# A change to a kernel

A Trainium2 kernel in raw Bass. Each change is traced through the code before it is run; then its result is given, and at the end why.

## The inputs

From the reference program:

~~~python
D_MODEL = 1024
BATCH = 1
SEQ = 512
DEPTH = 2
GRID_W = 64
CTX_LEN = 256
HEAD_DIM = 64
ATT_HEADS = (D_MODEL // 2) // HEAD_DIM
ATT_KV_HEADS = ATT_HEADS // 4
ATT_GROUP = ATT_HEADS // ATT_KV_HEADS
ATT_WIDTH = ATT_HEADS * HEAD_DIM
KV_WIDTH = ATT_KV_HEADS * HEAD_DIM
WINDOW = 128
BLOCK = 128
ROPE_BASE = 10000.0
RWKV_HEADS = (D_MODEL // 2) // HEAD_DIM
RWKV_WIDTH = RWKV_HEADS * HEAD_DIM
DECAY_LORA = 64
ICLR_LORA = 64
GATE_LORA = 128
MLP_HIDDEN = 4 * D_MODEL
N_EVEN = (DEPTH + 1) // 2
N_ODD = DEPTH // 2
NORM_EPS = 1e-6
GN_EPS = 64e-5
ATT_SPLITS = (ATT_WIDTH, KV_WIDTH, KV_WIDTH)
RWKV_SPLITS = (RWKV_WIDTH, RWKV_WIDTH, RWKV_WIDTH, DECAY_LORA, DECAY_LORA, ICLR_LORA, ICLR_LORA, GATE_LORA)
ATT_IN_WIDTH = ATT_WIDTH + 2 * KV_WIDTH
RWKV_IN_WIDTH = 3 * RWKV_WIDTH + 2 * DECAY_LORA + 2 * ICLR_LORA + GATE_LORA
AB_IN_WIDTH = ATT_IN_WIDTH + RWKV_IN_WIDTH
MIX_WIDTH = ATT_WIDTH + RWKV_WIDTH
F32 = jnp.float32
_drawn_inputs = setup_inputs
def setup_inputs(seed: int = 0) -> dict:
    key = jax.random.key(seed)
    ks = jax.random.split(key, 26)
    D = D_MODEL
    def nrm(k, shape, s):
        return jax.random.normal(k, shape, F32) * s
    return {
        'x': nrm(ks[0], (BATCH, SEQ, D), 1.0),
        'c': nrm(ks[1], (BATCH, D), 1.0),
        'ctx': nrm(ks[2], (BATCH, CTX_LEN, D), 1.0),
        'c_ctx': nrm(ks[3], (D,), 1.0),
        'mod_w': nrm(ks[4], (DEPTH, D, 6 * D), 0.5 * D ** -0.5),
        'mod_b': nrm(ks[5], (DEPTH, 6 * D), 0.02),
        'norm_g': 1.0 + nrm(ks[6], (DEPTH, 4, D), 0.02),
        'mlp_w1': nrm(ks[7], (DEPTH, D, MLP_HIDDEN), D ** -0.5),
        'mlp_w2': nrm(ks[8], (DEPTH, MLP_HIDDEN, D), MLP_HIDDEN ** -0.5),
        'ab_w_in': nrm(ks[9], (N_EVEN, D, AB_IN_WIDTH), D ** -0.5),
        'ab_w_out': nrm(ks[10], (N_EVEN, MIX_WIDTH, D), MIX_WIDTH ** -0.5),
        'att_sink': nrm(ks[11], (N_EVEN, ATT_HEADS), 0.5),
        'rwkv_mu': jax.random.uniform(ks[12], (N_EVEN, RWKV_IN_WIDTH), F32, 0.0, 1.0),
        'rwkv_w0': nrm(ks[13], (N_EVEN, 2, RWKV_WIDTH), 0.5),
        'rwkv_w2': nrm(ks[14], (N_EVEN, 2, DECAY_LORA, RWKV_WIDTH), 0.5 * DECAY_LORA ** -0.5),
        'rwkv_a0': nrm(ks[15], (N_EVEN, 2, RWKV_WIDTH), 0.5),
        'rwkv_a2': nrm(ks[16], (N_EVEN, 2, ICLR_LORA, RWKV_WIDTH), 0.5 * ICLR_LORA ** -0.5),
        'rwkv_g2': nrm(ks[17], (N_EVEN, GATE_LORA, RWKV_WIDTH), GATE_LORA ** -0.5),
        'rwkv_kk': 0.85 + nrm(ks[18], (N_EVEN, RWKV_WIDTH), 0.05),
        'rwkv_ka': 1.0 + nrm(ks[19], (N_EVEN, RWKV_WIDTH), 0.05),
        'rwkv_rk': nrm(ks[20], (N_EVEN, RWKV_HEADS, HEAD_DIM), 0.1),
        'rwkv_ln_w': 1.0 + nrm(ks[21], (N_EVEN, RWKV_WIDTH), 0.02),
        'rwkv_ln_b': nrm(ks[22], (N_EVEN, RWKV_WIDTH), 0.02),
        'conv_w_in': nrm(ks[23], (N_ODD, D, 3 * D), D ** -0.5),
        'conv_w': nrm(ks[24], (N_ODD, 3, D), 3.0 ** -0.5),
        'conv_w_out': nrm(ks[25], (N_ODD, D, D), D ** -0.5),
    }
def setup_inputs(seed=0):
    import zlib
    import numpy as np
    out = dict(_drawn_inputs(seed))
    spreads = {}
    factors = {'norm_g': 2.715,
     'att_sink': 64.0,
     'rwkv_w2': 2.894,
     'rwkv_kk': 61.21,
     'rwkv_ka': 2.758,
     'rwkv_ln_w': 38.814,
     'rwkv_ln_b': 34.924}
    for name, (base, spread) in spreads.items():
        noise = np.random.default_rng([zlib.crc32(name.encode()), seed]).standard_normal(out[name].shape)
        drawn = base * np.exp(spread * noise) if base else spread * noise
        out[name] = __import__('jax').numpy.asarray(drawn.astype(out[name].dtype))
    for name, factor in factors.items():
        out[name] = (out[name] * factor).astype(out[name].dtype)
    return out
~~~

## The kernel

This version passes the check below. Parts that the changes do not touch are left out, as marked.

~~~python
# ... lines 1 to 8 stand in the diff
    for name, n in table:
        out[name] = (at, n)
        at += n
    return out, at
def _constants(np, T, C, table):
# ... lines 14 to 24 left out
    out["cos"], out["sin"] = np.cos(ang), np.sin(ang)
    out["band_lo"] = np.where(c >= r, 0.0, -1e30)
# ... lines 27 to 35 stand in the diff
    from contextlib import ExitStack
    import concourse.bass as bass
# ... lines 38 to 40 left out
    MUL, ADD, SUB, MAX, MIN = ALU.mult, ALU.add, ALU.subtract, ALU.max, ALU.min
    P = 128
    T = A["x"].shape[2]
    C = A["ctx"].shape[2]
    KT = A["x"].shape[1]
    N = C + T
    D = KT * P
    EPS, GN_EPS = 1e-6, 64e-5
    DECAY = 0.6065306597126334
    HD = 64
    PAIRS = 4
    Q = 64
    G = 2 * N // P
    GD = N // P
# ... lines 55 to 67 left out
    def sb(stack, name, shape, dt=F32):
        return stack.enter_context(nc.sbuf_tensor(own(name), shape, dt))
# ... lines 70 to 96 left out
    def bank(i, lo=0, hi=512):
        return psum[i // 2][:, (i % 2) * 512 + lo:(i % 2) * 512 + hi]
    def K(name, lo=0, hi=None):
        a, n = cst_at[name]
        return cst[:, a + lo:a + (n if hi is None else hi)]
# ... lines 102 to 104 left out
    def R(name, lo=0, hi=None):
# ... lines 106 to 118 left out
        for _ in range(n):
            nc.tensor.matmul(out[:, 0:width], K("ones"), cst[:, 0:width], start=True, stop=True)
    TG = T // P
    def token_sums(pe, src, out, start, stop, groups=TG):
        for g in range(groups):
            last = nc.tensor.matmul(out[:, g:g + 1], src[:, g * P:(g + 1) * P], K("ones", 0, 1), start=start, stop=stop)
# ... lines 125 to 127 left out
            last = nc.tensor.matmul(out[:, g * P:(g + 1) * P], cols[:, g:g + 1].to_broadcast([P, P]), K("ident"),
                                    start=True, stop=True)
# ... lines 130 to 174 left out
    vT = mixed_in[:, 0:PAIRS * N].rearrange("p (a n) -> p a n", n=N)
    lora = mixed_in[:, PAIRS * N:(PAIRS + 2) * N].rearrange("p (a n) -> p a n", n=N)
    gT = mixed_in[:, (PAIRS + 2) * N:]
    lw = sb(mix, "lw", [P, PAIRS, 2, P])
# ... lines 179 to 185 left out
    both = ((lambda s, m: 2 * (2 * s + m), (C, N)), (lambda s, m: 2 * (2 * s + m) + 1, (0, C)))
# ... lines 187 to 198 left out
        S = sems(until_rwkv, "const_in", "x_in", "cst_in", "csig", "cs_ready", "eps_ready", "early_used", "rows_ready", "folded",
                 "mod_ready", "sq_ready", "sq_used", "acc_ready", "ssum_done", "total_ready", "root_ready", "inv_ready",
                 "rst_done", "hf_ready", "hs_ready", "hhi_ready", "h_even", "h_odd", "dve_chain")
# ... lines 202 to 356 left out
    xs = x[:].rearrange("p k t -> p (k t)")
    key_rot, key_swap, rope0, rope1 = xs[:, 0:N], xs[:, N:2 * N], xs[:, 3 * N:3 * N + T], xs[:, 3 * N + T:3 * N + 2 * T]
    vtok = xs[:, 2 * N:3 * N].rearrange("p (g c) -> p g c", c=P)
    neg_sink = small[:, 32:40]
# ... lines 361 to 367 stand in the diff
    NP = len(PIECES)
    LORA_BANK = (1, 2, 3, 4, 5, 6, 7, 1)
    sigma = [raw[kind][:].rearrange("p k m -> p (k m)")[:, 0:2 * N].rearrange("p (d n) -> p d n", d=2) for kind in range(2)]
# ... lines 371 to 385 stand in the diff
        return ((ap[:, 0:N], 0, N),) if d == 0 else ((ap[:, 0:C][:, ::-1], 0, C), (ap[:, C:N][:, ::-1], C, N))
    Q_AT, K_AT, SUM_AT, INV_AT = S_IN + 2, S_IN + 5, S_IN + 7, (S_IN + 8, S_IN + 9)
    with ExitStack() as st:
# ... lines 389 to 392 left out
        S = sems(until_rwkv, "csa_in", "later_in", "swap_in", "mus_ready", "pad_ready", "pad_used", "mixed", "rot_done", "roped",
                 "vt_done", "tanh_ready", "ksq_ready", "ksum_done", "kroot_ready", "kinv_ready", "kspread", "knormed", "dve_chain")
# ... lines 395 to 405 left out
        with nc.Block() as block:
# ... lines 407 to 422 left out
            def _(pe):
# ... lines 424 to 437 left out
                def lora_pieces():
                    pe.wait_ge(later_in, 16 * PAIRS)
                    pe.wait_ge(tile_free[(S_MOD - 2) % 2][1], nth(S_MOD - 2))
                    pe.wait_ge(tanh_ready, 1)
                    for i, (kind, seg, d) in enumerate(PIECES):
                        if i == 3:
                            pe.wait_ge(knormed, PAIRS)
                        if i == 4:
                            pe.wait_ge(mixed, 14)
                        if i == NP - 1:
                            pe.wait_ge(sig_ready, 1)
                        lo, hi = SEG[seg]
                        r = slice(d * HD, (d + 1) * HD)
                        nc.tensor.matmul(bank(LORA_BANK[i], 0, hi - lo), lw[r, 0, kind, :], lora[r, kind, lo:hi],
                                         start=True, stop=True).then_inc(lora_done, 1)
# ... lines 453 to 506 left out
            def _(act):
# ... lines 508 to 518 left out
                for n in range(S_IN, S_MOD):
# ... lines 520 to 522 left out
                    for m in range(2):
# ... lines 524 to 536 left out
                        else:
# ... lines 538 to 546 left out
                            for lo, hi in segs:
                                i = nc.scalar.activation(d[:, lo - first:hi - first], acc(n, m, lo, hi), ACT.Copy,
                                                         scale=mus[:, 0, j:j + 1])
# ... lines 550 to 561 left out
            def _(dve):
# ... lines 563 to 574 left out
                for j in range(15):
# ... lines 576 to 591 left out
                    if m or j == 14:
# ... lines 593 to 609 left out
                        if n == S_MOD - 2:
                            dve.wait_ge(sig_ready, 4)
                            for d in range(2):
                                nc.vector.tensor_tensor_scan(sigma[0][:, d], K("scan", 0, N), sigma[0][:, d], 0.0, MUL, ADD)\
# ... lines 614 to 617 left out
    AT_, BT, KTL = (sb(rw_sb, n, [P, 2, N]) for n in ("at", "bt", "kt"))
# ... lines 619 to 623 left out
    PC = sb(rw_sb, "PC", [P, 3, 2 * NCH])
# ... lines 625 to 631 stand in the diff
    msum = att_buf[:, NCSA:NCSA + TURNS * 256].rearrange("p (t m) -> p t m", m=256)
    with ExitStack() as st:
# ... lines 634 to 639 left out
        S = sems(until_rwkv, "s_done", "banded", "max_ready", "exp_ready", "pt_done", "pt_ready", "o_done", "o_ready", "ot_done",
                 "dve_chain")
# ... lines 642 to 644 left out
        def keys(b):
            return [j for j in (b - 1, b, b + 1) if 0 <= j < NQ]
# ... lines 647 to 652 left out
        with nc.Block() as block:
# ... lines 654 to 693 left out
            def _(act):
# ... lines 695 to 714 left out
                def exponentials(u):
                    i, b, h = units[u]
                    e = u % 4
                    act.wait_ge(max_ready, u + 1)
                    if u >= 2:
                        act.wait_ge(pt_done, u - 1)
                    if u >= 4:
                        act.wait_ge(o_ready, u - 3)
                    nc.scalar.activation(pr[u % 2][:, 0:width(u)], psum[u % 2][:, 0:width(u)], ACT.Exp,
                                         bias=nmx[:, e:e + 1], scale=HD ** -0.5,
                                         accum_out=rs[:, e:e + 1]).then_inc(exp_ready, 1)
                    nc.scalar.activation(es[:, e:e + 1], R("sink", 2 * i + h, 2 * i + h + 1), ACT.Exp,
                                         bias=nmx[:, e:e + 1], scale=1.0).then_inc(exp_ready, 1)
# ... lines 728 to 745 left out
            def _(pe):
                def scores(u):
# ... lines 748 to 754 left out
                    at = C + js[0] * P
# ... lines 756 to 790 left out
                        nc.tensor.transpose(transposed_at(u, 4), pr[u % 2][:, 4 * P:5 * P], K("ident"))\
# ... lines 792 to 798 left out
                        last = nc.tensor.transpose(bank(i, b * P, (b + 1) * P), oS[:, i, b, :], K("ident"))
                    last.then_inc(ot_done, 1)
            @block.vector
            def _(dve):
# ... lines 803 to 839 left out
                output(NU - 1)
# ... lines 841 to 851 stand in the diff
             ("LT", 1), ("MV", 0), ("RB", 0), ("MV", 1), ("RK", 0), ("b", 1), ("RB", 1), ("k", 0), ("RK", 1), ("k", 1))
    BY_ACT = ("a", "b", "k", "v", "MV")
    NACT = sum(kind in BY_ACT for kind, _ in ORDER)
# ... lines 855 to 866 stand in the diff
        m = ap.rearrange("p (m j) -> p m j", j=Q)
        return (m if d == 0 else m[:, ::-1, :]).rearrange("p (g c) j -> p c g j", c=2)
    with nc.Block() as block:
# ... lines 870 to 877 left out
        def _(pool):
            def modulation(n, t):
# ... lines 880 to 882 left out
                nc.gpsimd.tensor_tensor(r[:], r[:], cs[:, :, 0].unsqueeze(2).to_broadcast([P, KT, 256]), MUL)\
                    .then_inc(mprod_ready, 1)
                for i, w in enumerate((4, 2)):
                    pool.wait_ge(mprod_ready, 3 * b + i + 1)
                    nc.gpsimd.tensor_tensor(r[:, 0:w, :], r[:, 0:w, :], r[:, w:2 * w, :], ADD).then_inc(mprod_ready, 1)
                pool.wait_ge(mprod_ready, 3 * b + 3)
                nc.gpsimd.tensor_tensor(msum[:, t, :], r[:, 0, :], r[:, 1, :], ADD).then_inc(mod_used[n % 2], 1)
            def key_products(p):
                pool.wait_ge(sig_ready, NP * p + NP)
# ... lines 892 to 901 left out
            for p in range(PAIRS):
# ... lines 903 to 907 left out
                for t in range(TURNS):
# ... lines 909 to 922 stand in the diff
                                               src[:, g * P:(g + 1) * P], K("ident"))
                return last
            def products(i, d, kind):
# ... lines 926 to 941 stand in the diff
                                o, a, b = ring(i, h, at, at + Q)[half(c)], BT[r, d, t], RT[r, d, tr]
# ... lines 943 to 948 stand in the diff
                    for h in range(2):
                        for c in range(2):
                            for d in range(2):
                                at = (2 * (g - 3 * gg) + h) * Q
# ... lines 953 to 955 left out
            def chunk_matrices(p):
# ... lines 957 to 959 left out
                for i, (kind, d) in enumerate(ORDER):
                    if i >= 4:
                        pe.wait_ge(*evacuated(p, i - 4))
                    elif p:
                        pe.wait_ge(*((y0_ready, p), (am_ready, 2 * p), (g_ready, 2 * p - 1), (g_ready, 2 * p))[i])
                    else:
                        pe.wait_ge(sig_ready, NP)
# ... lines 967 to 970 left out
                    elif kind in ("a", "b", "k"):
                        last = token_major(i, {"a": AT_, "b": BT, "k": KTL}[kind][:, d, :])
                    elif kind == "MV":
                        if d == 0:
# ... lines 975 to 980 stand in the diff
                        last = products(i, d, kind)
# ... lines 982 to 1022 stand in the diff
                for d in range(2):
                    for h in range(2):
                        r = half(h)
                        z = GP[r, d, 0:Q] if s == 1 else Z[r, d, s - 2, :]
                        at = (2 * (s % 2) + d) * Q
# ... lines 1028 to 1040 left out
            def modulation(p):
                pe.wait_ge(bonus_ready, p + 1)
# ... lines 1043 to 1048 left out
            def bonus(p):
                pe.wait_ge(bs_ready, p + 1)
                if p < PAIRS - 1:
                    pe.wait_ge(sig_ready, NP * (p + 2))
                nc.tensor.matmul(bank(7), K("onesh"), bs[:], start=True, stop=True).then_inc(bonus_done, 1)
            def inverse(p):
# ... lines 1055 to 1087 stand in the diff
                            for c in range(2):
# ... lines 1089 to 1095 stand in the diff
                modulation(p)
                pe.wait_ge(ef_ready, 3 * p + 3)
                for d in range(2):
# ... lines 1099 to 1104 left out
                    last.then_inc(am_done, 1)
# ... lines 1106 to 1108 left out
                for g in range(GL):
                    for d in range(2):
                        for c in range(2):
                            for h in range(2):
                                at = (4 * d + g) * Q
                                last = nc.tensor.matmul(bank(6 + c, at, at + Q)[half(h)], EF[half(c), d, g + GC, h, 0, :],
                                                        RBT[half(c), d, g, h, :], start=True, stop=True)
                last.then_inc(rp_done, 1)
                for g in range(GL):
                    for d in range(2):
                        for c in range(2):
                            for h in range(2):
                                at = (4 * d + g) * Q
# ... lines 1122 to 1160 left out
        def _(act):
            def gate(p, i):
                kind, seg, d = PIECES[i]
                lo, hi = SEG[seg]
                act.wait_ge(lora_done, NP * p + i + 1)
# ... lines 1166 to 1172 stand in the diff
                nc.scalar.activation(Pp[:, d, :, 1:Q + 1], AT_[:, d, :].rearrange("p (n j) -> p n j", j=Q), ACT.Exp,
                                     scale=-DECAY).then_inc(decay_ready, 1)
                nc.scalar.activation(Pn[:, d, :], AT_[:, d, :], ACT.Exp, scale=DECAY).then_inc(decay_ready, 1)
            def keys(p):
                act.wait_ge(sig_ready, NP * p + NP)
                nc.scalar.activation(KTL[:], BT[:], ACT.Identity, scale=R("ka", p, p + 1), bias=oka[:, p:p + 1])\
                    .then_inc(kp_ready, 1)
            def reversed_values(p):
                act.wait_ge(prod_ready, 2 * p + 2)
                nc.scalar.activation(Pn[:, 0, 0:C], vT[:, p, 0:C][:, ::-1], ACT.Copy)
                nc.scalar.activation(Pn[:, 0, C:N], vT[:, p, C:N][:, ::-1], ACT.Copy).then_inc(vr_ready, 1)
            def chunk_matrices(p):
                for i, (kind, d) in enumerate(ORDER):
                    if kind not in BY_ACT:
                        continue
                    act.wait_ge(b_item, len(ORDER) * p + i + 1)
                    src = both_banks(PAIR_OF[i % 4])
# ... lines 1190 to 1192 left out
                    elif kind == "MV":
                        j = nc.scalar.activation(AM[:, :, 3 * d:3 * d + 3, :, 1, :].rearrange("p d g h j -> p d (g h) j"),
                                                 src.rearrange("p b (w j) -> p b w j", j=Q), ACT.Copy)
                    else:
# ... lines 1197 to 1227 stand in the diff
                    for d in range(2):
                        i = nc.scalar.activation(EF[:, d, 2 * k:2 * k + 2].rearrange("p g h w j -> p (g h w j)"),
                                                 bank(3 * d + k), ACT.Copy)
                    i.then_inc(ef_ready, 1)
                act.wait_ge(y0_done, p + 1)
                own = psum[2][:, :].rearrange("p (c d g j) -> p d c g j", c=2, d=2, j=Q)
                nc.scalar.activation(natural_chunks(rT[:, p, :], 0), own[:, 0], ACT.Copy).then_inc(y0a_ready, 1)
# ... lines 1235 to 1241 left out
        def _(dve):
            link = Chain(dve, rw_chain)
            def wide(name, dims, lo=0, hi=None):
                m = K(name, lo, hi).unsqueeze(1).unsqueeze(1)
                return m.to_broadcast([P, *dims, Q])
            def cumulate(p, d):
                dve.wait_ge(sig_ready, NP * p + 4)
                nc.vector.tensor_tensor_scan(AT_[:, d, :], K("scan"), AT_[:, d, :], 0.0, MUL, ADD).then_inc(cum_ready, 1)
# ... lines 1250 to 1253 left out
            def scaled_keys(p):
# ... lines 1255 to 1258 left out
                nc.vector.tensor_tensor(BT[:], BT[:], Pn[:], MUL).then_inc(prod_ready, 1)
# ... lines 1260 to 1276 left out
            def chunk_matrices(p):
                for i, (kind, d) in enumerate(ORDER):
                    if kind in BY_ACT:
                        continue
                    dve.wait_ge(b_item, len(ORDER) * p + i + 1)
# ... lines 1282 to 1292 stand in the diff
                    else:
                        src = both_banks(k, GL * Q).rearrange("p b (g j) -> p b g j", j=Q)
                        o = (RBT if kind == "RB" else RKT)[:, d].rearrange("p g h j -> p h g j")
                        j = nc.vector.tensor_tensor(o[:, :, :, ::-1] if d else o, src, wide("upper_eq", (2, GL)), MUL)
# ... lines 1297 to 1315 stand in the diff
                    at = (2 * (s % 2) + d) * Q
                    nc.vector.scalar_tensor_tensor(Z[:, d, s - 1, :], bank(6, at, at + Q),
# ... lines 1318 to 1322 left out
                nc.vector.tensor_tensor(rT[:, p, :], bank(6), rT[:, p, :], ADD).then_inc(y_ready, 1)
            def inverse(p):
# ... lines 1325 to 1342 stand in the diff
                nc.vector.tensor_tensor(mod[:, at:at + 2 * TURNS], bank(7, 0, 2 * TURNS), prm[:, at:at + 2 * TURNS], ADD)\
                    .then_inc(mod_added, 1)
# ... lines 1345 to 1348 left out
            def results(p):
# ... lines 1350 to 1354 left out
                for d in range(2):
                    dve.wait_ge(am_done, 2 * p + d + 1)
                    nc.vector.tensor_tensor(Am[:, d, :].rearrange("p (g c j) -> p c g j", c=2, j=Q),
                                            both_banks(d).rearrange("p b (g j) -> p b g j", j=Q), wide("eye64", (2, GD)),
                                            ADD).then_inc(am_ready, 1)
                dve.wait_ge(rp_done, p + 1)
# ... lines 1361 to 1398 left out
    with ExitStack() as st:
# ... lines 1400 to 1402 left out
        S = sems(top, "mean_done", "yc_ready", "gsq_ready", "gsum_done", "root_ready", "ginv_ready", "gate_done", "gated",
                 "spread_done", "yn_ready", "o_ready", "hi_made", "lo_made")
# ... lines 1405 to 1408 left out
        with nc.Block() as block:
# ... lines 1410 to 1415 left out
            def _(pe):
                for i in range(PAIRS):
                    nc.tensor.matmul(bank(i), K("onesh"), rT[:, i, :], start=True, stop=True).then_inc(mean_done, 1)
# ... lines 1419 to 1422 left out
                for i in range(PAIRS):
                    pe.wait_ge(gsq_ready, i + 1)
                    for g in range(TG):
                        at = 2 * (i * TG + g)
                        last = nc.tensor.matmul(gsum[:, at:at + 2], sq[i][:, g * P:(g + 1) * P], K("onesh")[:, ::HD],
                                                start=True, stop=True)
# ... lines 1429 to 1637 left out
                                nc.tensor.matmul(bank(5, t, t + 1), late[:, t * P:(t + 1) * P], K("ones", 0, 1),
                                                 start=True, stop=True)
# ... lines 1640 to 1649 left out
                            nc.tensor.matmul(bank(4), K("ones"), sq[k % 2][:], start=k == 0, stop=k == KT - 1)\
# ... lines 1651 to 1780 left out
                            nc.tensor.matmul(bank(5, t, t + 1), late[:, t * P:(t + 1) * P], K("ones", 0, 1), start=True,
                                             stop=True)
# ... lines 1783 to 1856 left out
        S = sems(top, "c_ready", "chi_ready", "clo_ready", "conv_chain")
# ... lines 1858 to 1899 left out
def kernel(**inputs):
# ... lines 1901 to 1905 left out
    T, C, D = v["x"].shape[1], v["ctx"].shape[1], v["x"].shape[2]
# ... lines 1907 to 1937 left out
    at, n = _columns(_PRM)
    prm = np.concatenate([parts[name].reshape(128, -1) for name, _ in _PRM], axis=1)
    assert prm.shape == (128, n)
    lw = np.stack([v["rwkv_w2"][0], v["rwkv_a2"][0]], 0).reshape(2, 128, 4, 128).transpose(2, 1, 0, 3)
# ... lines 1942 to 1956 left out
~~~

## The check

Each version is built for the chip and then run in the instruction-level simulator with its race detector on. The run must end, and the outputs must be finite and agree with the reference within bounds. A version can fail by a data race, a semaphore race, a deadlock, NaN or inf, wrong values, a read of memory that it has not written, or a refusal by the build. The simulator fills memory that was never written with NaN and refuses most reads of bytes that still belong to an earlier tile.

## Change 1, to the kernel above

~~~diff
--- before.py
+++ after.py
@@ -1,8 +1,8 @@
 _PRM = [("modb0", 48), ("modb1", 48), ("g00", 8), ("g01", 8), ("g02", 8), ("g03", 8), ("g10", 8), ("g11", 8),
         ("g12", 8), ("g13", 8), ("mu", 15), ("w0", 8), ("a0", 8), ("kk", 4), ("ka", 4), ("rk", 4), ("lnw", 4),
         ("lnb", 4), ("cw", 24), ("sink", 8), ("c", 16)]
-_CST = [("ident", 128), ("ones", 128), ("onesh", 128), ("scan", 768), ("nupper", 64), ("upper_eq", 64), ("nlvl1", 64),
-        ("eye64", 64), ("lvl", 5 * 64), ("fold", 2)]
+_CST = [("ident", 128), ("ones", 128), ("onesh", 128), ("scan", 768), ("nupper", 64), ("upper_eq", 64), ("nlvl1", 32),
+        ("eye64", 64), ("eye32", 32), ("lvl", 4 * 32), ("fold", 2), ("upper_half", 1)]
 _CSA = [("rot", 128), ("cos", 512), ("sin", 512), ("band_lo", 128), ("band_hi", 128)]
 def _columns(table):
     at, out = 0, {}
@@ -27,9 +27,11 @@
     out["band_hi"] = np.where(c <= r, 0.0, -1e30)
     out["scan"] = np.broadcast_to((np.arange(T + C) % 64 != 0)[None, :], (128, T + C))
     i, j = np.arange(128)[:, None] % 64, np.arange(64)[None, :]
-    l1 = (i // 2 == j // 2) & (i > j)
-    out["nupper"], out["upper_eq"], out["nlvl1"], out["eye64"] = -1.0 * (i < j), i <= j, -1.0 * l1, i == j
-    out["lvl"] = np.concatenate([(i // (2 * n) == j // (2 * n)) & (i // n > j // n) for n in (2, 4, 8, 16, 32)], 1)
+    out["nupper"], out["upper_eq"], out["eye64"] = -1.0 * (i < j), i <= j, i == j
+    a, b = i % 32, np.arange(32)[None, :]
+    out["nlvl1"], out["eye32"] = -1.0 * ((a // 2 == b // 2) & (a > b)), a == b
+    out["lvl"] = np.concatenate([(a // (2 * n) == b // (2 * n)) & (a // n > b // n) for n in (2, 4, 8, 16)], 1)
+    out["upper_half"] = i < 32
     out["fold"] = r % 32 == np.arange(2)[None, :]
     return np.concatenate([np.asarray(out[name]).astype(f) for name, _ in table], axis=1)
 def build(nc, A):
@@ -361,7 +363,8 @@
     NCH = N // Q
     GL = GD - GC
     TURNS = (S_OUT - S_MOD) // PAIRS
-    LVL = 5
+    LVL = 4
+    B = 32
     STEPS = NCH - 2
     PIECES = [(kind, seg, d) for kind in range(2) for seg in range(2) for d in range(2)]
     SEG = ((0, C), (C, N))
@@ -371,15 +374,15 @@
     g2 = lw[:].rearrange("p a k m -> p (a k m)")[:, 0:PAIRS * P]
     names = ("lora_done", "sig_ready", "cum_ready", "decay_ready", "kp_ready", "kpk_ready", "bb_ready", "prod_ready",
              "at_ready", "rt_ready", "vr_ready", "bs_ready", "bonus_done", "bonus_ready", "mod_done", "mod_added",
-             "mprod_ready", "b_item", "b_act", "b_dve", "b_done", "x_ready", "s1_done", "w_ready", "t_done", "xt_ready",
-             "s2_done", "xf_ready", "ef_done", "ef_ready", "rp_done", "rp_ready", "am_done", "am_ready",
+             "mprod_ready", "b_item", "b_act", "b_dve", "b_done", "x_ready", "s1_done", "w_ready", "xt_ready",
+             "s2_done", "corner_eye", "corner_done", "corner_ready", "low_done", "left_ready", "xf_ready", "ef_done", "ef_ready", "rp_done", "rp_ready", "am_done", "am_ready",
              "y0_done", "y0a_ready", "y0_ready", "g_done", "g_ready", "c_done", "z_ready", "y_done", "y_ready",
              "rw_chain", "ones_ready", "ksum_ready")
     g2_in, = sems(until_mlp, "g2_in")
     S = sems(until_mlp, *names, "x_back")
     (lora_done, sig_ready, cum_ready, decay_ready, kp_ready, kpk_ready, bb_ready, prod_ready, at_ready, rt_ready,
      vr_ready, bs_ready, bonus_done, bonus_ready, mod_done, mod_added, mprod_ready, b_item, b_act, b_dve, b_done,
-     x_ready, s1_done, w_ready, t_done, xt_ready, s2_done, xf_ready, ef_done, ef_ready, rp_done, rp_ready,
+     x_ready, s1_done, w_ready, xt_ready, s2_done, corner_eye, corner_done, corner_ready, low_done, left_ready, xf_ready, ef_done, ef_ready, rp_done, rp_ready,
      am_done, am_ready, y0_done, y0a_ready, y0_ready, g_done, g_ready, c_done, z_ready, y_done, y_ready, rw_chain,
      ones_ready, ksum_ready, x_back) = S
     def in_order(d, ap):
@@ -625,7 +628,8 @@
     AM = sb(rw_sb, "AM", [P, 2, GD, 2, 2, Q])
     btt, ktt, vtt = (sb(rw_sb, n, [P, 2, GD, P]) for n in ("b_tok", "k_tok", "v_tok"))
     XM = sb(rw_sb, "XM", [P, 2, 2, GD, 2, Q])
-    XT, MT = XM[:, 0], XM[:, 1]
+    MT = XM[:, 1]
+    XT, corner = (XM[:, i].rearrange("p d g h j -> p d (g h j)").rearrange("p d (m j) -> p d m j", j=Q) for i in range(2))
     RKT = sb(rw_sb, "RKT", [P, 2, GL, 2, Q])
     Rp = att_buf[:, 0:2 * T].rearrange("p (d t) -> p d t", d=2)
     Z = sb(rw_sb, "Z", [P, 2, STEPS, Q])
@@ -841,11 +845,13 @@
                 for i in range(PAIRS):
                     dve.wait_ge(ot_done, i + 1)
                     nc.vector.tensor_copy(attT[:, i, :], bank(i))
-    LT = xs[:, 0:2 * N].rearrange("p (d g q j) -> p d g q j", d=2, g=GD, q=2)
-    X = xs[:, 2 * N:4 * N].rearrange("p (d g q j) -> p d g q j", d=2, g=GD, q=2)
+    LT = xs[:, 0:2 * N].rearrange("p (d m j) -> p d m j", d=2, j=Q)
+    X = xs[:, 2 * N:3 * N].rearrange("p (d m j) -> p d m j", d=2, j=B)
+    XTB = xs[:, 3 * N:4 * N].rearrange("p (d m j) -> p d m j", d=2, j=B)
     EF = xs[:, 0:4 * N].rearrange("p (d g h w j) -> p d g h w j", d=2, g=GD, h=2, w=2)
     RBT = xs[:, 4 * N:4 * N + 2 * T].rearrange("p (d g h j) -> p d g h j", d=2, g=GL, h=2)
-    W1 = MT
+    W1 = corner[:, :, :, 0:B]
+    MS = 2 * GD
     Am, GP = kk2[:, :, 0, :], kk2[:, :, 1, :]
     PAIR_OF = (2, 1, 0, 3)
     ORDER = (("v", 0), ("M", 0), ("v", 1), ("M", 1), ("L", 0), ("a", 0), ("LT", 0), ("a", 1), ("L", 1), ("b", 0),
@@ -855,12 +861,16 @@
     NDVE = len(ORDER) - NACT
     def half(i):
         return slice(i * Q, (i + 1) * Q)
+    def quarter_of(q, b):
+        return slice(q * Q + b * B, q * Q + (b + 1) * B)
     def evacuated(p, i):
         kind = ORDER[i][0] in BY_ACT
         before = sum((k in BY_ACT) == kind for k, _ in ORDER[:i + 1])
         return (b_act, NACT * p + before) if kind else (b_dve, NDVE * p + before)
     def ring(i, b, lo=0, hi=384):
         return bank(2 * PAIR_OF[i % 4] + b, lo, hi)
+    def lora_at(i):
+        return (bank(4, 0, C), bank(6, 256, 256 + C), bank(7), bank(5))[i % 4]
     def both_banks(k, n=384):
         return psum[k][:, :].rearrange("p (b w) -> p b w", b=2)[:, :, 0:n]
     def natural_chunks(ap, d):
@@ -909,14 +919,15 @@
                     modulation(S_MOD + TURNS * p + t, t)
         @block.tensor
         def _(pe):
-            def lora_piece(p, i):
-                kind, seg, d = PIECES[i]
+            def lora_pieces(p, j):
+                kind, seg, _ = PIECES[2 * j]
                 lo, hi = SEG[seg]
-                r = slice(d * HD, (d + 1) * HD)
-                if i:
-                    pe.wait_ge(sig_ready, NP * p + i)
-                nc.tensor.matmul(bank(7, 0, hi - lo), lw[r, p, kind, :], lora[r, kind, lo:hi], start=True, stop=True)\
-                    .then_inc(lora_done, 1)
+                if j >= 2:
+                    pe.wait_ge(sig_ready, NP * p + 2 * (j - 1))
+                for d in range(2):
+                    r = slice(d * HD, (d + 1) * HD)
+                    nc.tensor.matmul(lora_at(2 * j + d), lw[r, p, kind, :], lora[r, kind, lo:hi], start=True, stop=True)\
+                        .then_inc(lora_done, 1)
             def token_major(i, src):
                 for g in range(GD):
                     last = nc.tensor.transpose(ring(i, g // 3, (g % 3) * P, (g % 3 + 1) * P),
@@ -926,16 +937,14 @@
                 for g in range(GC if kind in ("RB", "RK") else 0, GD):
                     for c in range(2):
                         for h in range(2):
-                            e, cx = h ^ c, c ^ d
+                            cx = c ^ d
                             r = half(h)
                             t = slice((2 * g + c) * Q, (2 * g + c + 1) * Q)
                             ta = slice((2 * g + cx) * Q, (2 * g + cx + 1) * Q)
                             tr = slice((2 * (g - GC) + c) * Q, (2 * (g - GC) + c + 1) * Q)
                             at = (g - (GC if kind in ("RB", "RK") else 0)) * Q
                             if kind == "LT":
-                                o, a, b = ring(i, cx, at, at + Q)[half(e)], BT[r, d, t], AT_[r, d, ta]
-                            elif kind == "L":
-                                o, a, b = ring(i, cx, at, at + Q)[half(e)], AT_[r, d, ta], BT[r, d, t]
+                                o, a, b = ring(i, h, at, at + Q)[half(cx)], BT[r, d, t], AT_[r, d, ta]
                             elif kind == "M":
                                 o, a, b = ring(i, h, at, at + Q)[half(c)], KTL[r, d, t], AT_[r, d, ta]
                             elif kind == "RB":
@@ -943,6 +952,17 @@
                             else:
                                 o, a, b = ring(i, h, at, at + Q)[half(c)], KTL[r, d, t], RT[r, d, tr]
                             last = nc.tensor.matmul(o, a, b, start=True, stop=True)
+                return last
+            def diagonal_blocks(i, d):
+                for g in range(GD):
+                    for c in range(2):
+                        for b in range(2):
+                            for h in range(2):
+                                at, cx = g * B, c ^ d
+                                t, ta = (2 * g + c) * Q + b * B, (2 * g + cx) * Q + b * B
+                                last = nc.tensor.matmul(ring(i, h, at, at + B)[quarter_of(cx, b)],
+                                                        AT_[half(h), d, ta:ta + B], BT[half(h), d, t:t + B],
+                                                        start=True, stop=True)
                 return last
             def masked_values(i, gg):
                 for g in range(3 * gg, 3 * gg + 3):
@@ -975,6 +995,8 @@
                             pe.wait_ge(*evacuated(p, ORDER.index(("M", 1))))
                             pe.wait_ge(*evacuated(p, ORDER.index(("v", 1))))
                         last = masked_values(i, d)
+                    elif kind == "L":
+                        last = diagonal_blocks(i, d)
                     else:
                         if kind in ("RB", "RK"):
                             pe.wait_ge(rt_ready, p + 1)
@@ -982,41 +1004,46 @@
                     last.then_inc(b_item, 1)
                 pe.sem_inc(b_done, 1)
             def first_product(p, lv, d):
-                pe.wait_ge(x_ready, 10 * p + 2 * lv + d + 1)
+                n = 2 * (LVL * p + lv) + d
+                pe.wait_ge(x_ready, 2 * p + n + 1)
                 if lv == 0:
                     pe.wait_ge(*evacuated(p, (18, 17)[d]))
-                for g in range(GD):
+                for m in range(MS):
                     for q in range(2):
-                        for e in range(2):
-                            last = nc.tensor.matmul(bank(2 * d + e, g * Q, (g + 1) * Q)[half(q)], LT[half(e), d, g, q, :],
-                                                    X[half(e), d, g, q, :], start=True, stop=True)
+                        for b in range(2):
+                            r = quarter_of(q, b)
+                            last = nc.tensor.matmul(bank(2 * d, m * B, (m + 1) * B)[r], LT[r, d, m, b * B:(b + 1) * B],
+                                                    X[r, d, m, :], start=True, stop=True)
                 last.then_inc(s1_done, 1)
-            def transposes(p, lv, d):
-                n = 10 * p + 2 * lv + d
-                for b in range(2):
-                    if lv or d:
-                        pe.wait_ge(xt_ready, 2 * (n - 1) + b + 1)
-                    else:
-                        pe.wait_ge(*evacuated(p, 16))
-                    for g in range(3 * b, 3 * b + 3):
-                        last = nc.tensor.transpose(bank(4 + b, (g - 3 * b) * P, (g - 3 * b + 1) * P),
-                                                   X[:, d, g].rearrange("p q j -> p (q j)"), K("ident"))
-                    last.then_inc(t_done, 1)
             def second_product(p, lv, d):
-                n = 10 * p + 2 * lv + d
+                n = 2 * (LVL * p + lv) + d
+                pe.wait_ge(xt_ready, 2 * p + n + 1)
                 pe.wait_ge(w_ready, n + 1)
-                pe.wait_ge(xt_ready, 2 * n + 2)
-                for g in range(GD):
-                    for e in range(2):
-                        for q in range(2):
-                            xt, w = XT[half(q), d, g, e, :], W1[half(q), d, g, e, :]
-                            if lv < LVL - 1:
-                                last = nc.tensor.matmul(bank(2 * d + q, g * Q, (g + 1) * Q)[half(e)], xt, w, start=True,
-                                                        stop=True)
-                            else:
-                                last = nc.tensor.matmul(bank(2 * d + e, g * Q, (g + 1) * Q)[half(q)], w, xt, start=True,
-                                                        stop=True)
+                for m in range(MS):
+                    for q in range(2):
+                        for b in range(2):
+                            r = quarter_of(q, b)
+                            last = nc.tensor.matmul(bank(2 * d + 1, m * B, (m + 1) * B)[r], XTB[r, d, m, :],
+                                                    W1[r, d, m, :], start=True, stop=True)
                 last.then_inc(s2_done, 1)
+            def corner_product(p, d):
+                pe.wait_ge(x_ready, 2 * (LVL + 1) * p + 2 * LVL + d + 1)
+                for m in range(MS):
+                    for q in range(2):
+                        r = quarter_of(q, 0)
+                        last = nc.tensor.matmul(bank(2 * d, m * B, (m + 1) * B)[quarter_of(q, 1)], LT[r, d, m, B:Q],
+                                                X[r, d, m, :], start=True, stop=True)
+                last.then_inc(corner_done, 1)
+            def lower_columns(p, d):
+                pe.wait_ge(xt_ready, 2 * (LVL + 1) * p + 2 * LVL + d + 1)
+                pe.wait_ge(corner_eye, p + 1)
+                pe.wait_ge(corner_ready, 2 * p + d + 1)
+                for m in range(MS):
+                    for q in range(2):
+                        r = quarter_of(q, 1)
+                        last = nc.tensor.matmul(bank(2 * d + 1, m * B, (m + 1) * B)[half(q)], corner[r, d, m, :],
+                                                XTB[r, d, m, :], start=True, stop=True)
+                last.then_inc(low_done, 1)
             def state_step(p, s):
                 if s > 1:
                     pe.wait_ge(z_ready, 2 * STEPS * p + 2 * (s - 1))
@@ -1055,33 +1082,28 @@
                 def step(s):
                     if p:
                         state_step(p - 1, s)
-                def piece(i):
-                    if p < PAIRS - 1:
-                        lora_piece(p + 1, i)
                 pe.wait_ge(*evacuated(p, 19))
                 for lv in range(LVL):
                     first_product(p, lv, 0)
                     step(2 * lv + 1)
-                    transposes(p, lv, 0)
-                    if lv < 2:
-                        piece(4 * lv)
-                    if lv == 3:
-                        bonus(p)
                     first_product(p, lv, 1)
-                    if lv < 2:
-                        piece(4 * lv + 1)
-                    transposes(p, lv, 1)
-                    if lv < 2:
-                        piece(4 * lv + 2)
+                    if p < PAIRS - 1:
+                        lora_pieces(p + 1, lv)
                     second_product(p, lv, 0)
                     step(2 * lv + 2)
-                    if lv < 2:
-                        piece(4 * lv + 3)
                     second_product(p, lv, 1)
+                corner_product(p, 0)
+                step(2 * LVL + 1)
+                corner_product(p, 1)
+                bonus(p)
+                lower_columns(p, 0)
+                step(2 * LVL + 2)
+                lower_columns(p, 1)
             def results(p):
                 if p:
                     state_output(p - 1)
                 pe.wait_ge(xf_ready, 2 * p + 2)
+                pe.wait_ge(left_ready, 2 * p + 2)
                 for k in range(3):
                     for g in (2 * k, 2 * k + 1):
                         for h in range(2):
@@ -1089,7 +1111,7 @@
                                 for d in range(2):
                                     at = (2 * (g % 2) + h) * P
                                     last = nc.tensor.matmul(bank(3 * d + k, at, at + P)[half(c)],
-                                                            XT[half(c ^ d), d, g, h ^ c, :],
+                                                            XT[half(c ^ d), d, h * GD + g, :],
                                                             AM[half(c ^ d), d, g, h].rearrange("p w j -> p (w j)"),
                                                             start=True, stop=True)
                     last.then_inc(ef_done, 1)
@@ -1166,7 +1188,7 @@
                 if i == 0:
                     act.wait_ge(b_done, p)
                 o = (BT if kind else AT_)[:, d, lo:hi]
-                nc.scalar.activation(o[:, ::-1] if d else o, bank(7, 0, hi - lo), ACT.Sigmoid,
+                nc.scalar.activation(o[:, ::-1] if d else o, lora_at(i), ACT.Sigmoid,
                                      bias=R("a0" if kind else "w0", 4 * d + p, 4 * d + p + 1)).then_inc(sig_ready, 1)
             def exponentials(p, d):
                 act.wait_ge(cum_ready, 2 * p + d + 1)
@@ -1197,31 +1219,25 @@
                         dst = {"b": btt, "k": ktt, "v": vtt}[kind]
                         j = nc.scalar.activation(dst[:, d].rearrange("p (b g) c -> p b (g c)", b=2), src, ACT.Copy)
                     j.then_inc(b_act, 1)
-            def inverse_rows(p, lv, d):
-                for b in range(2):
-                    n = 2 * (10 * p + 2 * lv + d) + b
-                    act.wait_ge(t_done, n + 1)
-                    nc.scalar.activation(XT[:, d, 3 * b:3 * b + 3].rearrange("p g e j -> p (g e j)"), bank(4 + b, 0, 384),
-                                         ACT.Copy).then_inc(xt_ready, 1)
+            def corner_unit(p):
+                act.wait_ge(b_done, p + 1)
+                nc.scalar.activation(corner[:, :, :, B:Q].rearrange("p d m j -> p (d m) j"),
+                                     K("eye32").unsqueeze(1).to_broadcast([P, 2 * MS, B]), ACT.Copy).then_inc(corner_eye, 1)
+            def left_columns(p, d):
+                act.wait_ge(xt_ready, 2 * (LVL + 1) * p + 2 * LVL + d + 1)
+                nc.scalar.activation(XT[:, d, :, 0:B], XTB[:, d], ACT.Copy, scale=K("upper_half")).then_inc(left_ready, 1)
             def inverse(p):
-                def piece(i):
-                    if p < PAIRS - 1:
+                corner_unit(p)
+                if p < PAIRS - 1:
+                    for i in range(NP):
                         gate(p + 1, i)
-                for lv in range(LVL):
-                    inverse_rows(p, lv, 0)
-                    if lv < 2:
-                        piece(4 * lv)
-                        piece(4 * lv + 1)
-                    if lv == 3 and p < PAIRS - 1:
-                        exponentials(p + 1, 0)
-                    inverse_rows(p, lv, 1)
-                    if lv < 2:
-                        piece(4 * lv + 2)
-                        piece(4 * lv + 3)
-                    if lv == 2 and p < PAIRS - 1:
-                        keys(p + 1)
-                    if lv == 3 and p < PAIRS - 1:
-                        exponentials(p + 1, 1)
+                        if i == NP // 2:
+                            exponentials(p + 1, 0)
+                        if i == NP - 2:
+                            exponentials(p + 1, 1)
+                    keys(p + 1)
+                for d in range(2):
+                    left_columns(p, d)
             def results(p):
                 for k in range(3):
                     act.wait_ge(ef_done, 3 * p + k + 1)
@@ -1282,11 +1298,12 @@
                     k = PAIR_OF[i % 4]
                     src = both_banks(k).rearrange("p b (g j) -> p b g j", j=Q)
                     if kind == "LT":
-                        j = nc.vector.tensor_tensor(LT[:, d].rearrange("p g q j -> p q g j"), src, wide("nupper", (2, GD)),
-                                                    MUL)
+                        j = nc.vector.tensor_tensor(LT[:, d].rearrange("p (h g) j -> p h g j", h=2), src,
+                                                    wide("nupper", (2, GD)), MUL)
                     elif kind == "L":
-                        o = X[:, d].rearrange("p g q j -> p q g j")
-                        j = nc.vector.tensor_tensor(o, src, wide("nlvl1", (2, GD)), MUL)
+                        j = nc.vector.tensor_tensor(X[:, d].rearrange("p (h g) j -> p h (g j)", h=2).rearrange(
+                            "p h (g j) -> p h g j", j=B), both_banks(k, GD * B).rearrange("p b (g j) -> p b g j", j=B),
+                            K("nlvl1").unsqueeze(1).unsqueeze(1).to_broadcast([P, 2, GD, B]), MUL)
                     elif kind == "M":
                         j = nc.vector.tensor_tensor(MT[:, d].rearrange("p g h j -> p h g j"), src, wide("nupper", (2, GD)),
                                                     MUL)
@@ -1297,19 +1314,29 @@
                     j.then_inc(b_dve, 1)
                     if kind == "L":
                         dve.wait_ge(*evacuated(p, i))
-                        o = X[:, d].rearrange("p g q j -> p (g q) j")
-                        nc.vector.tensor_tensor(o, o, K("eye64").unsqueeze(1).to_broadcast([P, 2 * GD, Q]), ADD)\
+                        nc.vector.tensor_tensor(X[:, d], X[:, d], K("eye32").unsqueeze(1).to_broadcast([P, MS, B]), ADD)\
                             .then_inc(x_ready, 1)
+            def blocks_turned(p, lv, d):
+                dve.wait_ge(x_ready, 2 * (LVL + 1) * p + 2 * lv + d + 1)
+                nc.vector.transpose(XTB[:, d].rearrange("p m j -> p (m j)"), X[:, d].rearrange("p m j -> p (m j)"))\
+                    .then_inc(xt_ready, 1)
             def level_mask(p, lv, d):
-                dve.wait_ge(s1_done, 10 * p + 2 * lv + d + 1)
-                nc.vector.tensor_tensor(W1[:, d].rearrange("p g e j -> p e g j"),
-                                        both_banks(d).rearrange("p b (g j) -> p b g j", j=Q),
-                                        wide("lvl", (2, GD), lv * Q, (lv + 1) * Q), MUL).then_inc(w_ready, 1)
+                dve.wait_ge(s1_done, 2 * (LVL * p + lv) + d + 1)
+                nc.vector.tensor_tensor(W1[:, d], bank(2 * d, 0, MS * B).rearrange("p (m j) -> p m j", j=B),
+                                        K("lvl", lv * B, (lv + 1) * B).unsqueeze(1).to_broadcast([P, MS, B]), MUL)\
+                    .then_inc(w_ready, 1)
             def level_add(p, lv, d):
-                dve.wait_ge(s2_done, 10 * p + 2 * lv + d + 1)
-                o = (X if lv < LVL - 1 else XT)[:, d].rearrange("p g q j -> p q g j")
-                nc.vector.tensor_tensor(o, o, both_banks(d).rearrange("p b (g j) -> p b g j", j=Q), ADD)\
-                    .then_inc(x_ready if lv < LVL - 1 else xf_ready, 1)
+                dve.wait_ge(s2_done, 2 * (LVL * p + lv) + d + 1)
+                nc.vector.tensor_tensor(X[:, d], X[:, d], bank(2 * d + 1, 0, MS * B).rearrange("p (m j) -> p m j", j=B), ADD)\
+                    .then_inc(x_ready, 1)
+            def corner_out(p, d):
+                dve.wait_ge(corner_done, 2 * p + d + 1)
+                nc.vector.tensor_copy(W1[:, d], bank(2 * d, 0, MS * B).rearrange("p (m j) -> p m j", j=B))\
+                    .then_inc(corner_ready, 1)
+            def lower_out(p, d):
+                dve.wait_ge(low_done, 2 * p + d + 1)
+                nc.vector.tensor_copy(XT[:, d, :, B:Q], bank(2 * d + 1, 0, MS * B).rearrange("p (m j) -> p m j", j=B))\
+                    .then_inc(xf_ready, 1)
             def state_step(p, s):
                 dve.wait_ge(c_done, STEPS * p + s)
                 for d in range(2):
@@ -1325,18 +1352,27 @@
                 def step(s):
                     if p:
                         state_step(p - 1, s)
+                for d in range(2):
+                    blocks_turned(p, 0, d)
                 for lv in range(LVL):
                     level_mask(p, lv, 0)
                     step(2 * lv + 1)
                     level_mask(p, lv, 1)
                     if p < PAIRS - 1 and lv in (1, 2):
                         cumulate(p + 1, lv - 1)
-                    if lv == 3:
-                        dve.wait_ge(bonus_done, p + 1)
-                        nc.vector.tensor_tensor(vT[:, p, C:N], bank(7), vT[:, p, C:N], MUL).then_inc(bonus_ready, 1)
                     level_add(p, lv, 0)
+                    blocks_turned(p, lv + 1, 0)
                     step(2 * lv + 2)
                     level_add(p, lv, 1)
+                    blocks_turned(p, lv + 1, 1)
+                corner_out(p, 0)
+                step(2 * LVL + 1)
+                corner_out(p, 1)
+                dve.wait_ge(bonus_done, p + 1)
+                nc.vector.tensor_tensor(vT[:, p, C:N], bank(7), vT[:, p, C:N], MUL).then_inc(bonus_ready, 1)
+                lower_out(p, 0)
+                step(2 * LVL + 2)
+                lower_out(p, 1)
             def modulation(p):
                 dve.wait_ge(mod_done, p + 1)
                 at = 16 + 2 * TURNS * p
~~~

### Trace

1. Hunks in order.
- Constants: `nlvl1` becomes 32 wide and `lvl` 4*32. New `eye32` is 32 wide and `upper_half` 1 wide.
- `LVL` 5→4, `B = 32`. `t_done` goes; `corner_eye`, `corner_done`, `corner_ready`, `low_done`, `left_ready` come.
- `XT` and `corner` are views of `XM` with 12 blocks of 64. `LT`, `X`, `XTB` are views of `xs`. `W1` is the left half of `corner`.
- `lora_at` uses bank 4, bank 6 columns 256:512, bank 7 and bank 5.
- PE: `lora_pieces`, `diagonal_blocks`, new products, `corner_product`, `lower_columns`; the PE transposes go.
- ACT: `corner_unit`, `left_columns`, and gates in one run.
- DVE: `blocks_turned`, `corner_out`, `lower_out`.

2. Sizes. N=768, GD=6, MS=12. `X` holds 2*12*32=768 words, which is `xs[:, 2N:3N]`; `XTB` fills the next N. `LT` holds 2*12*64=1536=2N. The constant table shrinks from 1730 to 384+768+64+64+32+64+32+128+2+1=1539 columns. `i < 32` has shape (128,1), matching width 1. No space question arises.

3. Is the block layout consistent? `LT` goes to `ring(i, h, ...)[half(cx)]` and is stored as `"p (h g) j"`, so m=h*6+g. `diagonal_blocks` writes bank h, columns g*32, partitions `quarter_of(cx, b)`, stored under the same m. `results` reads `XT[half(c ^ d), d, h * GD + g, :]`. All three agree.

4. Is the mathematics right? `LT` holds -Lᵀ. `first_product` gives -L_bb X_bb, masked for n=2,4,8,16. `second_product` has `XTB` as lhsT, so it gives X·W. After four levels each 32-block is inverted. `corner_product` takes `LT[r, d, m, B:Q]` at quarter 0 and gives -L10 X0 in quarter 1. `lower_columns` multiplies [W, I]ᵀ by X1ᵀ, giving the upper-right block in rows 0 to 31 and X1ᵀ in rows 32 to 63. `left_columns` gives X0ᵀ above and zero below through `scale=K("upper_half")`. That is the whole transposed inverse. The 32×32 blocks of the DVE transpose are what the Trainium skill's VectorE page describes, and they are exactly what `XTB` needs.

5. Counts. `x_ready` rises 2+8=10 per p. `first_product` waits for 2p+8p+2lv+d+1: p=0, lv=0, d=0 gives 1; p=1, lv=2, d=1 gives 16; p=3, lv=3, d=1 gives 38. `xt_ready` also rises 10; `left_columns` waits for 10p+9+d, which is `blocks_turned(p, 4, d)`. `corner_done`, `corner_ready`, `low_done`, `left_ready`, `xf_ready` rise 2 per p, `corner_eye` 1. State steps run 1 to 8 in the levels, then 9 and 10, equal to STEPS=10. Counts close.

6. Is `corner` free when ACT writes `eye32`? `pe.sem_inc(b_done, 1)` is not attached to a matmul, so it alone proves little. ACT evacuates ("k", 1), item 19, and so has waited for `b_item` 20, attached to a later matmul than the reads of `MT`. W1 and the unit part are disjoint columns, and `lower_columns` waits for `corner_eye` and `corner_ready`. Closed.

7. `XTB` against the old `EF`: DVE writes it after its `b_item` waits, which come from PE work behind the previous pair's reads of `EF`. New `EF` writes wait for `ef_done`, behind `left_ready` and `xf_ready`. `level_add` waits for `s2_done` before X changes, and `blocks_turned` waits for `x_ready` before reading it. `corner_out` also copies quarters 0 and 2, which hold finished level-3 products. Closed.

8. Operands: K=32 at starts 0, 32, 64, 96 are legal tile positions. `lower_columns` has K=32 with 64 output partitions at 0 or 64. In each bank two row tiles write different quadrants, so no quadrant is shared by concurrent row tiles. The Trainium skill does not state a limit on mixing a 32-row with a 64-column tile.

9. Deadlock? PE issues pieces 0,1 at lv 0, 2,3 at lv 1, before `second_product(p, lv, 0)`. DVE `cumulate(p + 1, 0)` at lv 1 needs four gates, all reachable. ACT's `exponentials(p + 1, 0)` follows gate 4, from PE lv 2, which DVE reaches after its cumulate. `lora_pieces` at j=2 waits for two gates, at j=3 for four. `bonus` waits for eight. No cycle.

10. Are the lora banks free? Bank 4/5 was item 16's; the wait for `evacuated(p, 18)` is on the same DVE counter and later, so it covers 16. Bank 7 is covered by item 19. Reuse by pieces 4 to 7 waits for the matching gates. `state_output` writes the whole of bank 6 only after `bonus` waited for all eight gates. By address, nothing overlaps.

11. Is bank 6 free as a bank? `lora_at(1)` is `bank(6, 256, 256 + C)`. State steps use `at = (2 * (s % 2) + d) * Q`, columns 0 to 255 of bank 6, on the same quadrants. Take p=1. PE runs `step(1)`, writing columns 128:256, then `first_product(p, 0, 1)`, then `lora_pieces(2, 0)`. For j=0 the guard `if j >= 2` is false, so the piece 1 matmul writes bank 6 without any wait on DVE's read. DVE, after `c_done`, reads `bank(6, at, at + Q)` in `scalar_tensor_tensor`. The z wait comes only at `step(2)`, which is after the lora matmul. `first_product(p, 0, 1)` waits for `x_ready`, already given before the inverse began. Nothing orders the PE write and the DVE read.

12. The reverse pairing is also open. ACT's gate 1 reads bank 6 columns 256:512 over all partitions after `lora_done`. PE goes on to `step(2)`, writing columns 0:128, behind `w_ready`, `xt_ready` and `z_ready`, none of which come from that gate; DVE reads bank 6 after that too. At j=2 pieces 4 and 5 wait for gates 0 and 1, but not for DVE's read of step 5.

13. Does a disjoint column range excuse it? The Trainium skill's PSUM page says two different engines on one bank × quadrant at once collide even with disjoint columns, reads included, and asks for guarding by bank × quadrant. The replaced code kept lora in bank 7 alone, away from bank 6. p=0 is clean, since `step` does nothing there; p=1 is the first exposure.

14. Weighing. The algebra, counts, lifetimes and waits hold by address. The defect is bank 6 shared between unordered state steps and lora pieces from p=1 on, a PSUM bank conflict. It is met before any output is compared. The remaining doubt is whether the detector compares banks or only bytes; by bytes the version should pass. The forecast is a race report on bank 6.

Verdict before the run: it fails with a data race (chance of passing: 45 in 100).

### Result

The version failed with a data race.

~~~text
PsumBankConflict: PSUM bank conflict (core 0): PE WRITE(bank3) and the earlier DVE READ(bank3) both use PSUM bank 6, partitions 0-31, and nothing orders them: the earlier instruction is DVE instruction #403 and engine PE is only synchronized with DVE instructions through #398.
Prior Instruction I-10496 : DVE TensorScalarPtr out=[dt.float32@Z_set+640:[[1280, 128], [1, 64]]] in=[dt.float32@bank3_set+192:[[1024, 128], [1, 64]], dt.float32@PC_set+13:[[72, 128], [1, 1]], dt.float32@kk2_set+3904:[[6144, 128], [1, 64]]] op0=AluOpType.mult reverse0=False op1=AluOpType.add reverse1=False apply_transpose=False is_tensor_scalar_addr=False is_scalar_tensor_tensor=True is_tensor_tensor_scan=False negate_second_output=False  update:S[z_ready]++1
Current Instruction I-5441 :  PE Matmult out=[dt.float32@bank3_set+256:[[1024, 128], [1, 256]]] in=[dt.float32@mixed_in_set+330752:[[5120, 64], [1, 256]], dt.float32@lw_set+66048:[[1024, 64], [1, 128]]] start_tensor_calc=True stop_tensor_calc=True tile_size=(64, 128) tile_position=(64, 0)  update:S[lora_done]++1
~~~

## Trying a fix

Step 11 found it: `lora_at(1)` writes `bank3_set+256` of bank 6, while DVE reads `bank3_set+192` for step 1, d=1 (`Z_set+640`). Row 64 and `lw_set+66048` give piece 1 of pair 2. One repair puts the lora pieces outside bank 6, neighbours in different banks, and each reused bank guarded by its earlier gate.

~~~diff
--- before.py
+++ after.py
@@ -871,5 +871,6 @@
         return bank(2 * PAIR_OF[i % 4] + b, lo, hi)
     def lora_at(i):
-        return (bank(4, 0, C), bank(6, 256, 256 + C), bank(7), bank(5))[i % 4]
+        lo, hi = SEG[PIECES[i][1]]
+        return bank((4, 5, 7)[i % 3], 0, hi - lo)
     def both_banks(k, n=384):
         return psum[k][:, :].rearrange("p (b w) -> p b w", b=2)[:, :, 0:n]
@@ -923,6 +924,6 @@
                 kind, seg, _ = PIECES[2 * j]
                 lo, hi = SEG[seg]
-                if j >= 2:
-                    pe.wait_ge(sig_ready, NP * p + 2 * (j - 1))
+                if j:
+                    pe.wait_ge(sig_ready, NP * p + 2 * j - 1)
                 for d in range(2):
                     r = slice(d * HD, (d + 1) * HD)
~~~

Banks 4, 5 and 7 rotate, so piece i reuses the bank of piece i-3. The pair 2j, 2j+1 needs gates through 2j-2, which is `2 * j - 1` increments. Bank 6 is left to the state steps. The new waits for 1, 3 and 5 gates need only pieces already issued; the fifth gate precedes `exponentials(p + 1, 0)`, so no cycle forms. The remaining risk is a later fault in pair 1 or beyond that this one hid. Chance of passing: 80 in 100.

The patched version passed the check.

The run confirms that bank 6 was the fault and that the three new waits close no cycle; nothing was run on a chip. The patch cures it and gives up the fourth bank. The waits for 1, 3 and 5 gates guard bank reuse. Each stands before both pieces, though piece 2j alone would need one gate less. No run tested either hunk alone.

## Why change 1 failed

The rule is on the Trainium skill's PSUM page: two different engines on one bank × quadrant at once collide whatever the columns, reads included.

Before the change `bank(7, 0, hi - lo)` kept the lora pieces off the bank of the state steps, and `pe.wait_ge(sig_ready, NP * p + i)` made each later piece wait for the gate before it.

A chip would be harmed if the accesses overlapped: the page reports `PSUM_COLLISION` and wrong data in reads. Not run there.

The trace in hindsight. The forecast of a race report on bank 6 was right, and step 11 decided it. The counts of steps 2 and 5 hold: 1539 constant columns, 10 rises of `x_ready` per pair, waits of 1, 16 and 38.

The open doubt in step 14, "whether the detector compares banks or only bytes", is settled: the reported columns are disjoint, so it compares banks. Step 12's reverse pairing was not reported, but it follows from the same shared bank, and the patched version does not have it. Step 7 on `EF` and step 10 on `state_output` rest partly on left-out lines. The two row tiles per bank in step 8 fit `corner_product` and `lower_columns`; `first_product` and `second_product` use four per bank, each writing its own quadrant, so no quadrant is shared there either. The doubt in step 8 about mixed tile widths gets no chip answer from a simulator pass.

To carry over. When a change moves matmul outputs to another PSUM bank, list every engine that uses that bank × quadrant in the same phase, and find the wait that orders each pair, even where the columns are disjoint. When the rotation of banks changes, recompute the reuse wait for each piece.
